# A change to a kernel

A Trainium2 kernel in Tile for eight cores. Each change is traced through the code before it is run; then its result is given, and at the end why.

## The inputs

From the reference program:

~~~python
D_MODEL = 1024
BATCH = 1
SEQ = 256
DEPTH = 2
CHUNK = 64
Q_BLOCK = 128
SSD_HEADS = 16
SSD_HEAD_DIM = 64
SSD_INNER = SSD_HEADS * SSD_HEAD_DIM
SSD_GROUPS = 2
SSD_STATE = 128
SSD_CONV = 4
SSD_CONV_DIM = SSD_INNER + 2 * SSD_GROUPS * SSD_STATE
SB_HEADS = 8
SB_HEAD_DIM = 64
SB_WIDTH = SB_HEADS * SB_HEAD_DIM
MLA_HEADS = 8
MLA_Q_RANK = 256
MLA_KV_RANK = 128
MLA_NOPE = 64
MLA_ROPE = 32
MLA_V = 64
ROPE_THETA = 10000.0
FOX_HEADS = 8
FOX_HEAD_DIM = 64
FOX_WIDTH = FOX_HEADS * FOX_HEAD_DIM
EVEN_IN = SSD_INNER + SSD_CONV_DIM + SSD_HEADS + 3 * SB_WIDTH
EVEN_OUT = SSD_INNER + SB_WIDTH
ODD_IN = MLA_Q_RANK + MLA_KV_RANK + MLA_ROPE + 3 * FOX_WIDTH + FOX_HEADS
ODD_OUT = MLA_HEADS * MLA_V + FOX_WIDTH
MOE_GROUPS = 4
MOE_EXPERTS_PER_GROUP = 4
MOE_EXPERTS = MOE_GROUPS * MOE_EXPERTS_PER_GROUP
MOE_TOP_K = 2
MOE_FF = 256
DEEPNORM_ALPHA = (2.0 * DEPTH) ** 0.25
DEEPNORM_BETA = (8.0 * DEPTH) ** -0.25
LN_EPS = 1e-5
RMS_EPS = 1e-6
N_EVEN = (DEPTH + 1) // 2
~~~

The reference program's inputs, by name, type and shape, before any split over the cores:

~~~text
x: bfloat16 [1, 256, 1024]
ev_w_in: bfloat16 [1, 1024, 4112]
ev_conv_w: bfloat16 [1, 4, 1536]
ev_conv_b: bfloat16 [1, 1536]
ev_dt_bias: bfloat16 [1, 16]
ev_a_log: bfloat16 [1, 16]
ev_d_skip: bfloat16 [1, 16]
ev_norm_g: bfloat16 [1, 1024]
ev_w_out: bfloat16 [1, 1536, 1024]
od_w_in: bfloat16 [1, 1024, 1960]
od_q_norm_g: bfloat16 [1, 256]
od_w_q_up: bfloat16 [1, 256, 768]
od_kv_norm_g: bfloat16 [1, 128]
od_w_kv_up: bfloat16 [1, 128, 1024]
od_f_bias: bfloat16 [1, 8]
od_w_out: bfloat16 [1, 1024, 1024]
ln1_g: bfloat16 [2, 1024]
ln1_b: bfloat16 [2, 1024]
ln2_g: bfloat16 [2, 1024]
ln2_b: bfloat16 [2, 1024]
moe_w_group: bfloat16 [2, 1024, 4]
moe_b_group: bfloat16 [2, 4]
moe_w_expert: bfloat16 [2, 1024, 16]
moe_b_expert: bfloat16 [2, 16]
moe_w_gate: bfloat16 [2, 16, 1024, 256]
moe_w_up: bfloat16 [2, 16, 1024, 256]
moe_w_down: bfloat16 [2, 16, 256, 1024]
~~~

## The kernel

This version passes the check below. Parts that the changes do not touch are left out, as marked.

~~~python
import math
import ml_dtypes
import numpy as np
from concourse import mybir, bass
AF = mybir.ActivationFunctionType
ALU = mybir.AluOpType
AX = mybir.AxisListType
BF = mybir.dt.bfloat16
F32 = mybir.dt.float32
RG = [list(range(8))]
NEG = -1.0e30
ALPHA = 4.0 ** 0.25
DBG = None
def input_shard_spec():
    c = ("core_a", "core_b", "hbm")
    return {
        "moe_w_gate": (None, c, None, None),
        "moe_w_up": (None, c, None, None),
        "moe_w_down": (None, c, None, None),
        "od_w_q_up": (None, None, c),
        "od_w_kv_up": (None, None, c),
    }
# ... lines 23 to 25 left out
        for ct, j in enumerate((r, 8 + r // 4, 10 + r // 4)):
# ... lines 27 to 38 left out
def kernel(tc, ins, outs):
    nc = tc.nc
    V, S, G, T = nc.vector, nc.scalar, nc.gpsimd, nc.tensor
    out = outs[0]
    sel_np, selg_np, rope_np = _consts()
    MSC = 1.0 / math.sqrt(96.0)
    d_sel, d_selg = nc.inline_tensor(sel_np, name="cst_s"), nc.inline_tensor(selg_np, name="cst_g")
    d_rope = nc.inline_tensor(rope_np, name="cst_r")
    ET = mybir.EngineType
    NOSYNC = mybir.DependencyInfo(mybir.DependencyClass.NoSync, mybir.DependencyReason.DATA)
    SYNC = mybir.DependencyInfo(mybir.DependencyClass.Sync, mybir.DependencyReason.DATA)
    def dep(a, b, info=NOSYNC):
        tc.add_manual_dep(a.ins, b.ins.name, info, reason="order")
    phase = {"pre": None, "acts": []}
    def act_set(name):
        p = S.preload_act_table_set(name)
        for a in phase["acts"]:
            dep(p, a)
        phase["pre"], phase["acts"] = p, []
    def A(o, i, func, **kw):
        r = S.activation(o, i, func, **kw)
        if phase["pre"] is not None:
            dep(r, phase["pre"])
        phase["acts"].append(r)
        return r
    opened = {}
    def mm(o, l, r, start, stop):
        q0, n = o.base_partition(), o.shape[0]
        quads = range(q0 // 32, (q0 + n + 31) // 32)
        have = opened.setdefault(o.name, {})
        first = [q for q in quads if q not in have]
        assert not first or len(first) == len(quads)
        i = T.matmul(o, lhsT=l, rhs=r, start=bool(first), stop=stop, skip_group_check=True)
        for q in quads:
            if first:
                have[q] = i
            else:
                dep(i, have[q])
        return i
    with tc.sbuf_pool(name="sb", bufs=1) as pool, tc.sbuf_pool(name="rot", bufs=2) as rot, tc.psum_pool(name="ps", bufs=7) as psp, tc.psum_pool(name="pw", bufs=1) as pwp, tc.manual_schedule(engines={ET.PE, ET.SP}):
        cnt = [0]
        def sb(shape, dt=BF, name=None):
            cnt[0] += 1
            return pool.tile(shape, dt, name=f"{name or 't'}_{cnt[0]}")
        def tmp(shape, dt, tag):
            cnt[0] += 1
            return rot.tile(shape, dt, name=f"{tag}_{cnt[0]}", tag=tag)
        def ps(shape=(128, 512), dt=F32):
            cnt[0] += 1
            return psp.tile(list(shape), dt, name=f"p_{cnt[0]}", tag="bank")
        wt = sb([128, 512], BF, "wt")
        V.memset(wt[:], 0.0)
        pwt = pwp.tile([128, 512], F32, name="pwt")
        def warm(n):
            for _ in range(n):
                T.matmul(pwt[:], lhsT=wt[:, 0:128], rhs=wt[:], start=True, stop=True, skip_group_check=True)
# ... lines 95 to 99 left out
        one_b = sb([128, 128], BF, "one_b")
        G.memset(one_b[:], 1.0)
        def mask(o, src, cmp, fill, sgn):
            G.affine_select(out=o, in_=src, pattern=[[sgn, 128]], compare_op=cmp, fill=fill, base=0, channel_multiplier=-sgn)
        cb = sb([128, 768], BF, "cb")
        ident, neg_strict, neg_causal, neg_causal_r = (cb[:, 128 * i_:128 * i_ + 128] for i_ in range(4))
        TRI = cb[:, 512:768]
# ... lines 107 to 113 left out
        NTRI = sb([128, 256], BF, "NTRI")
# ... lines 115 to 129 left out
        W = ins["ev_w_in"][0].rearrange("(k p) f -> p k f", p=128)
        wtm = sb([128, 8, 66], BF, "wtm")
        wcv = pool.tile([128, 3, 8, 128], BF, name="wcv", tag="win")
# ... lines 133 to 155 left out
        wo0y = pool.tile([128, 8, 1024], BF, name="wo0y", tag="wo")
# ... lines 157 to 159 left out
        mg, mu, md = [], [], []
        for l in range(2):
            mg.append(pool.tile([128, 2, 8, 256], BF, name=f"mg{l}", tag=f"mg{l}"))
            mu.append(pool.tile([128, 2, 8, 256], BF, name=f"mu{l}", tag=f"mu{l}"))
            md.append(pool.tile([128, 2, 2, 1024], BF, name=f"md{l}", tag=f"md{l}"))
        def load_wo0():
            wo = ins["ev_w_out"][0]
            nc.sync.dma_start(out=wo0s[:], in_=wo[1024:1536].rearrange("(k p) f -> p k f", p=64))
            load_wo0y(0)
        def load_wo0y(q):
            return nc.sync.dma_start(out=wo0y[:, 2 * q:2 * q + 2], in_=ins["ev_w_out"][0][256 * q:256 * q + 256].rearrange("(k p) f -> p k f", p=128))
        def load_router(l):
            r = [nc.sync.dma_start(out=wr[:, l, :, 0:4], in_=ins["moe_w_group"][l].rearrange("(k p) e -> p k e", p=128))]
            nc.sync.dma_start(out=wr[:, l, :, 4:20], in_=ins["moe_w_expert"][l].rearrange("(k p) e -> p k e", p=128))
            nc.sync.dma_start(out=br[:, l, 0:4], in_=ins["moe_b_group"][l:l + 1, :])
            nc.sync.dma_start(out=br[:, l, 4:20], in_=ins["moe_b_expert"][l:l + 1, :])
            return r
        def load_gu(l, es=(0, 1), part=0):
            r = []
            for e in es:
                if part in (0, 1):
                    r.append(nc.sync.dma_start(out=mg[l][:, e], in_=ins["moe_w_gate"][l, e].rearrange("(k p) f -> p k f", p=128)))
                if part in (0, 2):
                    r.append(nc.sync.dma_start(out=mu[l][:, e], in_=ins["moe_w_up"][l, e].rearrange("(k p) f -> p k f", p=128)))
            return r
        def load_md(l):
            r = []
            for e in range(2):
                r.append(nc.sync.dma_start(out=md[l][:, e], in_=ins["moe_w_down"][l, e].rearrange("(k p) f -> p k f", p=128)))
            return r
        v2 = sb([67, 128], BF, "v2")
        selg = sb([16, 2, 128], BF, "selg")
        def late_loads():
            r = []
            for n, nm in enumerate(("ln1_g", "ln1_b", "ln2_g", "ln2_b")):
                r.append(nc.sync.dma_start(out=v2[16 * n:16 * n + 16, :], in_=ins[nm][:, :].rearrange("l (k p) -> (l k) p", p=128)))
            r.append(nc.sync.dma_start(out=v2[64:66, :], in_=ins["od_q_norm_g"][0].rearrange("(k p) -> k p", p=128)))
            r.append(nc.sync.dma_start(out=v2[66:67, :], in_=ins["od_kv_norm_g"][0].rearrange("(k p) -> k p", p=128)))
            r.append(nc.sync.dma_start(out=selg[:], in_=d_selg[bass.ds(pid, 1)].rearrange("o e j m -> (o e) j m")))
            return r
# ... lines 200 to 209 left out
        def dbg(name, ap):
            if DBG == name:
                t = sb(list(ap.shape), BF, "dbg")
                V.tensor_copy(t[:], ap)
                n = 1
                for s_ in ap.shape[1:]:
                    n *= s_
                o = out.tensor if False else out[0]
                nc.sync.dma_start(out=o.flatten()[0:ap.shape[0] * n].rearrange("(p f) -> p f", f=n), in_=t[:])
                return True
        xT = sb([128, 8, 256], BF, "xT")
        for a in range(2):
            for h in range(2):
                p = ps([128, 4, 128], BF)
                for k in range(4):
                    T.transpose(p[:, k, :], xt[:, a, (4 * h + k) * 128:(4 * h + k + 1) * 128], ident)
                if h == 0:
                    V.tensor_copy(xT[:, 0:4, a * 128:a * 128 + 128], p[:])
                else:
                    A(xT[:, 4:8, a * 128:a * 128 + 128], p[:], AF.Copy)
            if a == 0:
                warm(1)
        if dbg("xT", xT[:].rearrange("p k t -> p (k t)")):
            return
        def bt(ap):
            return ap.unsqueeze(1).to_broadcast([128, 8, 32])
        def bt4(ap):
            return ap.unsqueeze(1).to_broadcast([128, 4, 32])
        def kk(tiles, k):
            return tiles[k // 4][:, k % 4, :]
        def bk(ap, n):
            return ap.unsqueeze(2).to_broadcast([128, n, 32])
        def v3(p, lo=0):
            return p[:, lo:lo + 256].rearrange("p (k t) -> p k t", t=32)
# ... lines 244 to 258 left out
        V.tensor_copy(hvf[:], pv[:, 16:20])
        def softplus_cols(xb, shape, name):
            m = sb(shape, F32, name + "m")
            V.tensor_scalar(m[:], xb, 40.0, None, op0=ALU.min)
            A(m[:], m[:], AF.Exp)
            l = sb(shape, F32, name + "l")
            A(l[:], m[:], AF.Ln, bias=1.0)
            o = sb(shape, F32, name + "o")
            V.tensor_tensor(o[:], l[:], xb, op=ALU.max)
            return o
        pcv = [ps() for _ in range(3)]
        pad = sb([128, 4, 259], BF, "pad")
        G.memset(pad[:, :, 0:3], 0.0)
        def proj(ct):
            for k in range(8):
                mm(pcv[ct][:, 0:256], wcv[:, ct, k], xT[:, k], k == 0, k == 7)
        def zlogits(p, last):
            mm(p[:, 0:256], k0[:, 0:128], q0[:], True, False)
            mm(p[:, 0:128], ident, neg_strict, False, last)
            mm(p[:, 256:384], k0[:, 128:256], q0[:, 128:256], True, False)
            mm(p[:, 256:384], ident, neg_strict, False, last)
        pz1 = ps()
        zlogits(pz1, True)
        warm(5)
        dtb = sb([128, 2, 2], F32, "dtb")
        V.tensor_tensor(dtb[:], pvv3[:, :, 64:66], hvf[:, 0:2].unsqueeze(1).to_broadcast([128, 2, 2]), op=ALU.add)
        ea = sb([128, 2], F32, "ea")
        A(ea[:], hvf[:, 2:4], AF.Exp)
        dt = softplus_cols(dtb[:], [128, 2, 2], "dt")
        da = sb([128, 2, 2], F32, "da")
        V.scalar_tensor_tensor(da[:], dt[:], -1.0, ea[:].unsqueeze(1).to_broadcast([128, 2, 2]), op0=ALU.mult, op1=ALU.mult)
        dah = sb([128, 2, 2, 2], BF, "dah")
        V.tensor_copy(dah[:, 0], da[:])
        V.tensor_tensor(dah[:, 1], da[:], dah[:, 0], op=ALU.subtract)
        zc = pool.tile([128, 384], F32, name="zc", tag="zc")
        V.tensor_scalar(zc[:], pz1[:, 0:384], 40.0, None, op0=ALU.min)
        A(zc[:], zc[:], AF.Exp)
        lz = pool.tile([128, 384], F32, name="lz", tag="lz")
        A(lz[:], zc[:], AF.Ln, bias=1.0)
        v0 = sb([128, 2, 64], BF, "v0")
        V.tensor_copy(v0[:], pvv3[:, :, 0:64])
        spz = sb([128, 384], F32, "spz")
        V.tensor_tensor(spz[:], lz[:], pz1[:, 0:384], op=ALU.max)
        sph_ = sb([128, 2, 384], BF, "sphl")
        A(sph_[:, 0], spz[:], AF.Copy)
        V.tensor_tensor(sph_[:, 1], spz[:], sph_[:, 0], op=ALU.subtract)
        pac = ps()
        for hl in range(2):
            mm(pac[:, 0:2], TRI[:, 0:128], dah[:, hl, 0, :], hl == 0, hl == 1)
        for hl in range(2):
            mm(pac[:, 2:4], TRI[:, 128:256], dah[:, hl, 0, :], False, False)
            mm(pac[:, 2:4], TRI[:, 0:128], dah[:, hl, 1, :], False, hl == 1)
        nac = sb([128, 2, 2], F32, "nac")
        V.tensor_scalar(nac[:].rearrange("p a h -> p (a h)"), pac[:, 0:4], -1.0, None, op0=ALU.mult)
        L = sb([128, 2, 384], BF, "L")
        pl = ps()
        for h in range(2):
            for hl in range(2):
                dab = [dah[:, hl, a, h:h + 1].to_broadcast([128, 128]) for a in range(2)]
                mm(pl[:, 256 * h:256 * h + 256], dab[0], TRI, h + hl == 0, False)
                mm(pl[:, 256 * h + 128:256 * h + 256], dab[1], TRI[:, 0:128], False, hl == 1)
        mm(pv[:, 0:16], v1[:], selt[:], False, True)
        mm(pv[0:64, 20:21], one_b[0:1, 0:64], rowv[:, 4:5], False, True)
        mm(pv[64:128, 20:21], one_b[0:1, 0:64], rowv[:, 5:6], False, True)
        cvc = sb([128, 21], F32, "cvc")
        V.tensor_copy(cvc[:, 0:16], pv[:, 0:16])
        V.tensor_copy(cvc[:, 20:21], pv[:, 20:21])
        diag = sb([128, 12, 128], BF, "diag")
        for k in range(4):
            G.tensor_scalar(diag[:, 4 + k, :], ident, cvc[:, 5 + k:6 + k], None, op0=ALU.mult)
            A(diag[:, 8 + k, :], ident, AF.Copy, scale=cvc[:, 10 + k:11 + k])
        proj(0)
        proj(1)
        pz2 = ps()
        zlogits(pz2, False)
        for hl in range(2):
            mm(pz2[:, 0:256], NTRI[:, 0:128], sph_[:, hl, 0:256], False, False)
            mm(pz2[:, 128:256], NTRI[:, 128:256], sph_[:, hl, 256:384], False, hl == 1)
            mm(pz2[:, 256:384], NTRI[:, 0:128], sph_[:, hl, 256:384], False, hl == 1)
        for h in range(2):
            seg = pool.tile([128, 384], F32, name=f"seg{h}", tag=("zc", "lz")[h])
            V.tensor_scalar(seg[:, 0:256], pl[:, 256 * h:256 * h + 256], nac[:, 0, h:h + 1], 0.0, op0=ALU.add, op1=ALU.min)
            V.tensor_scalar(seg[:, 256:384], pl[:, 256 * h + 128:256 * h + 256], nac[:, 1, h:h + 1], 0.0, op0=ALU.add, op1=ALU.min)
            A(L[:, h], seg[:], AF.Exp)
        wsb = sb([128, 384], BF, "wsb")
        A(wsb[:], pz2[:, 0:384], AF.Exp)
        proj(2)
        V.tensor_copy(pad[:, 2, 3:259], pcv[2][:, 0:256])
        xcv = sb([128, 256], F32, "xcv")
        V.tensor_scalar(xcv[:], pcv[0][:, 0:256], cvc[:, 3:4], None, op0=ALU.mult)
        for k in range(3):
            V.scalar_tensor_tensor(xcv[:, 3 - k:256], pcv[0][:, 0:253 + k], cvc[:, k:k + 1], xcv[:, 3 - k:256], op0=ALU.mult, op1=ALU.add)
        V.tensor_copy(pad[:, 1, 3:259], pcv[1][:, 0:256])
        psb = ps()
        psi = mm(psb[0:64, 0:256], v0[:, 0, :], wsb[:, 0:256], True, False)
        mm(psb[0:64, 128:256], v0[:, 1, :], wsb[:, 256:384], False, True)
        dep(load_wo0y(1), psi, SYNC)
        load_wo0y(2)
        load_wo0y(3)
        late_loads()
        sbo = sb([64, 256], BF, "sbo")
        V.tensor_copy(sbo[:], psb[0:64, 0:256])
        if dbg("sbo", sbo[:]):
            return
        def bcast(o, i, pat, kind, **kw):
            with tc.collective(replica_groups=RG, shared_outs=[o], sems=1) as cc:
                inc = cc.remote_dma_broadcast_einops(o, i, remote_sem=cc.sems[0], **{kind: pat}, **kw)
                cc.wait_inc(cc.sems[0], 16, acquire=[o])
        def bcasts(oi, pat, kind):
            with tc.collective(replica_groups=RG, shared_outs=[o for o, _ in oi], sems=len(oi)) as cc:
                for j, (o, i) in enumerate(oi):
                    cc.remote_dma_broadcast_einops(o, i, remote_sem=cc.sems[j], **{kind: pat})
                for j, (o, i) in enumerate(oi):
                    cc.wait_inc(cc.sems[j], 16, acquire=[o])
        sr = sb([64, 8, 32], BF, "sr")
        bcast(sr[:], sbo[:], "R p (S t) -> S p R t", "rearrange")
        act_set("silu_and_others")
        for ct in (1, 2):
            for k in range(4):
                mm(pcv[ct][:, 256:512], diag[:, ct * 4 + k, :], pad[:, ct, k:k + 256], k == 0, k == 3)
        xsT = sb([128, 256], BF, "xsT")
        o1 = A(xsT[:], xcv[:], AF.Silu, bias=cvc[:, 4:5])
        BT = sb([128, 256], BF, "BT")
        o2 = A(BT[:], pcv[1][:, 256:512], AF.Silu, bias=cvc[:, 9:10])
        dep(o2, o1)
        CT = sb([128, 256], BF, "CT")
        o3 = A(CT[:], pcv[2][:, 256:512], AF.Silu, bias=cvc[:, 14:15])
        dep(o3, o2)
        xsf = sb([128, 256], F32, "xsf")
        dep(A(xsf[:], xcv[:], AF.Silu, bias=cvc[:, 4:5]), o3)
        xsd = sb([128, 2, 128], BF, "xsd")
        pt = ps([128, 2, 128], BF)
# ... lines 391 to 407 left out
        def pos_half(h):
            for d in range(4 * h, 4 * h + 4):
                for r in range(8):
                    mm(pos[:, 32 * d:32 * d + 32], wo0s[:, r, d * 128:d * 128 + 128], sr[:, r, :], r == 0, r == 7)
        pos = ps()
        M = sb([128, 2, 384], BF, "M")
        py = ps()
# ... lines 415 to 417 left out
        for h in range(2):
            mm(py[64 * h:64 * h + 64, 0:256], xsd[:, 0, 64 * h:64 * h + 64], M[:, h, 0:256], True, False)
            mm(py[64 * h:64 * h + 64, 128:256], xsd[:, 1, 64 * h:64 * h + 64], M[:, h, 256:384], False, True)
        pos_half(0)
        pos_half(1)
        y2 = sb([128, 256], F32, "y2")
        V.scalar_tensor_tensor(y2[:], xsf[:], cvc[:, 20:21], py[:, 0:256], op0=ALU.mult, op1=ALU.add)
        yz = sb([128, 256], F32, "yz")
        yzi = V.tensor_tensor(yz[:], y2[:], sz[:], op=ALU.mult)
        if dbg("yz", yz[:]):
            return
        y3 = sb([128, 3, 256], BF, "y3")
        A(y3[:, 2], yz[:], AF.Square)
        V.tensor_scalar(y3[:, 0], yz[:], cvc[:, 15:16], None, op0=ALU.mult)
        V.scalar_tensor_tensor(y3[:, 1], yz[:], cvc[:, 15:16], y3[:, 0], op0=ALU.mult, op1=ALU.subtract)
        act_set("natural_log_exp_and_others")
        yr = sb([128, 3, 8, 32], BF, "yr")
        bcast(yr[:], y3[:], "R p c (S t) -> S p c R t", "rearrange")
        def layer_norm(pre, gcol, bcol, name, last=False):
            p = ps()
            for h in range(2):
                st = tmp([128, 4, 2, 32], BF, f"sq{h}")
                A(st[:, :, 1, :], pre[h][:], AF.Square)
                V.tensor_copy(st[:, :, 0, :], pre[h][:])
                for k in range(4):
                    mm(p[:, 0:64], o1024[:], st[:, k].rearrange("p c t -> p (c t)"), h + k == 0, h + k == 4)
            warm(3 if last else 5)
            m2 = tmp([128, 32], F32, "m2")
            A(m2[:], p[:, 0:32], AF.Square)
            var = tmp([128, 32], F32, "var")
            vi = V.tensor_tensor(var[:], p[:, 32:64], m2[:], op=ALU.subtract)
            A(var[:], var[:], AF.Ln, bias=eps[:, 0:1])
            rs = tmp([128, 32], F32, "rs")
            A(rs[:], var[:], AF.Exp, scale=-0.5)
            u, u3, xb, xf = ([tmp([128, 4, 32], dt_, f"{nm}{h}") for h in range(2)] for nm, dt_ in (("u", F32), ("u3", F32), ("xb", BF), ("xf", F32)))
            gv = [bk(vec[:, gcol + 4 * h:gcol + 4 * h + 4], 4) for h in range(2)]
            bv = [bk(vec[:, bcol + 4 * h:bcol + 4 * h + 4], 4) for h in range(2)]
            for h in (1, 0):
                dep(V.tensor_tensor(u[h][:], pre[h][:], bt4(p[:, 0:32]), op=ALU.subtract), vi)
            G.tensor_tensor(u[1][:], u[1][:], gv[1], op=ALU.mult)
            V.tensor_tensor(u[0][:], u[0][:], gv[0], op=ALU.mult)
            prev = None
            for o_, i_, w_, op_ in [(u3[h], u[h], bt4(rs[:]), ALU.mult) for h in range(2)] + [(xb[h], u3[h], bv[h], ALU.add) for h in range(2)]:
                cur = V.tensor_tensor(o_[:], i_[:], w_, op=op_)
                if prev is not None:
                    dep(cur, prev)
                prev = cur
            if last:
                return None, xb
            for h in range(2):
                V.tensor_tensor(xf[h][:], u3[h][:], bv[h], op=ALU.add)
            return xf, xb
        def lo_part(xf, xb):
            lo = [tmp([128, 4, 32], BF, f"lo{h}") for h in range(2)]
            for h in range(2):
                V.tensor_tensor(lo[h][:], xf[h][:], xb[h][:], op=ALU.subtract)
            return lo
        warm(3)
        t2 = sb([128, 8, 32], F32, "t2")
        V.scalar_tensor_tensor(t2[:], xo[:], ALPHA, v3(pos), op0=ALU.mult, op1=ALU.add)
        pss = ps()
        for r in range(8):
            arr = mm(pss[:, 0:32], o1024[:], yr[:, 2, r, :], r == 0, r == 7)
        rr = sb([128, 32], F32, "rr")
        A(rr[:], pss[:, 0:32], AF.Ln, bias=eps[:, 1:2])
        rrs = sb([128, 32], F32, "rrs")
        A(rrs[:], rr[:], AF.Exp, scale=-0.5)
        for i_ in load_gu(0, (0,)) + load_router(0) + load_gu(0, (1,), 1):
            dep(i_, arr, SYNC)
        poh = [ps(), ps()]
        def outp(h):
            for d in range(4):
                for r in range(8):
                    mm(poh[h][:, 64 * d:64 * d + 64], wo0y[:, r, (4 * h + d) * 128:(4 * h + d) * 128 + 128], yr[:, 0:2, r, :], r == 0, r == 7)
        outp(0)
        outp(1)
        pv2 = ps()
        mm(pv2[:, 0:67], v2[:], ident[0:67, 0:67], True, True)
        vec = sb([128, 67], F32, "vec")
        A(vec[:], pv2[:, 0:67], AF.Copy)
        warm(1)
        pre = []
        for h in range(2):
            po3 = poh[h][:, 0:256].rearrange("p (d c t) -> p d c t", d=4, c=2)
            t0, t1 = tmp([128, 4, 32], F32, "t0"), tmp([128, 4, 32], F32, "t1")
            pre.append(tmp([128, 4, 32], F32, f"pre{h}"))
            A(t0[:], po3[:, :, 1, :], AF.Copy)
            V.tensor_tensor(t1[:], po3[:, :, 0, :], t0[:], op=ALU.add)
            V.tensor_tensor(t1[:], t1[:], bt4(rrs[:]), op=ALU.mult)
            V.tensor_tensor(pre[h][:], t1[:], t2[:, 4 * h:4 * h + 4], op=ALU.add)
        xf, xb = layer_norm(pre, 0, 16, "l1")
        Wd = ins["od_w_in"][0].rearrange("(k p) f -> p k f", p=128)
        wsh = pool.tile([128, 8, 416], BF, name="wsh", tag="win")
        wfq = sb([128, 8, 128], BF, "wfq")
        wfv = sb([128, 8, 65], BF, "wfv")
        wqu = sb([128, 2, 128], BF, "wqu")
        wkv = sb([128, 128], BF, "wkv")
        fb = sb([1, 1], BF, "fb")
        rope = sb([128, 256], F32, "rope")
        ropo = sb([128, 32], F32, "ropo")
        def load_od():
            r = [nc.sync.dma_start(out=wsh[:], in_=Wd[:, :, 0:416])]
            r.append(nc.sync.dma_start(out=wfq[:, :, 0:64], in_=Wd[:, :, bass.ds(pid * 64 + 416, 64)]))
            nc.sync.dma_start(out=wfq[:, :, 64:128], in_=Wd[:, :, bass.ds(pid * 64 + 928, 64)])
            nc.sync.dma_start(out=wfv[:, :, 0:64], in_=Wd[:, :, bass.ds(pid * 64 + 1440, 64)])
            nc.sync.dma_start(out=wfv[:, :, 64:65], in_=Wd[:, :, bass.ds(pid * 1 + 1952, 1)])
            nc.sync.dma_start(out=wqu[:, :, 0:96], in_=ins["od_w_q_up"][0].rearrange("(k p) f -> p k f", p=128))
            nc.sync.dma_start(out=wkv[:], in_=ins["od_w_kv_up"][0])
            nc.sync.dma_start(out=fb[:], in_=ins["od_f_bias"][0:1, bass.ds(pid, 1)])
            nc.sync.dma_start(out=rope[64:128, :], in_=d_rope[:, :])
            nc.sync.dma_start(out=ropo[64:128, :], in_=d_rope[:, bass.ds(pid * 32, 32)])
            return r
        wo1b = []
        def load_wo1(h):
            if not wo1b:
                wo1b.append(pool.tile([128, 8, 1024], BF, name="wo1", tag="wo"))
            wo = ins["od_w_out"][0]
            a, c = h // 2, h % 2
            return [nc.sync.dma_start(out=wo1b[0][64 * a:64 * a + 64, 4 * c:4 * c + 4], in_=wo[512 * a + 256 * c:512 * a + 256 * c + 256].rearrange("(k p) f -> p k f", p=64))]
        def moe(l, xf, xb):
            xr = [tmp([128, 8, 4, 32], BF, f"xr{h}") for h in range(2)]
            bcasts([(xr[h][:], xb[h][:]) for h in range(2)], "R p k t -> S p R k t", "repeat")
            lo = lo_part(xf, xb)
            pl = ps()
            mm(pl[0:32, 0:20], one_b[0:1, 0:32], br[:, l, :], True, False)
            for k in range(8):
                mm(pl[0:32, 0:20], kk(xb, k), wr[:, l, k, :], False, False)
            warm(2)
            for k in range(8):
                rlast = mm(pl[0:32, 0:20], kk(lo, k), wr[:, l, k, :], False, k == 7)
            if l == 0:
                for i_ in load_gu(0, (1,), 2):
                    dep(i_, rlast, SYNC)
            lg = pl
            sc = tmp([32, 16], F32, "sc")
            V.tensor_reduce(sc[:, 0:1], lg[0:32, 0:4], axis=AX.X, op=ALU.max)
            V.tensor_scalar(sc[:, 1:2], sc[:, 0:1], -1.0, None, op0=ALU.mult)
            ge = tmp([32, 4], F32, "ge")
            A(ge[:], lg[0:32, 0:4], AF.Exp, bias=sc[:, 1:2], accum_out=sc[:, 2:3])
            pen = tmp([32, 4], F32, "pen")
            V.tensor_scalar(pen[:], lg[0:32, 0:4], sc[:, 0:1], NEG, op0=ALU.is_lt, op1=ALU.mult)
            el = tmp([32, 4, 4], F32, "el")
            V.tensor_tensor(el[:], lg[0:32, 4:20].rearrange("p (g e) -> p g e", e=4), pen[:].unsqueeze(2).to_broadcast([32, 4, 4]), op=ALU.add)
            elf = el[:].rearrange("p g e -> p (g e)")
            V.max(sc[:, 8:16], elf)
            V.tensor_scalar(sc[:, 3:4], sc[:, 8:9], -1.0, None, op0=ALU.mult)
            ee = tmp([32, 16], F32, "ee")
# ... lines 565 to 575 left out
            for e in range(2):
                for f in range(2):
# ... lines 578 to 590 left out
                    elif e == 0:
                        pgb = ps()
                        for j in range(2):
                            mm(pgb[:, 256 * j:256 * j + 256], selg[:, j, :], gr[:].rearrange("e r t -> e (r t)"), True, True)
                        A(gb[:].rearrange("p j t -> p (j t)"), pgb[:], AF.Copy)
                    sg = tmp([128, 256], BF, f"sg{e}")
                    first = A(sg[:], p[:, 0:256], AF.Silu)
                    if e + f == 0:
                        for i_ in load_md(l) + (load_od() if l == 0 else []):
                            dep(i_, first, SYNC)
                        held = (p, sg)
                        continue
                    for ff, (p_, sg_) in ((0, held), (1, (p, sg))) if e + f == 1 and e == 0 else ((f, (p, sg)),):
                        s2 = tmp([128, 256], BF, "s2")
                        V.tensor_tensor(s2[:], p_[:, 256:512], gb[:, e, :], op=ALU.mult)
                        V.tensor_tensor(hid[:, 2 * e + ff, :], sg_[:], s2[:], op=ALU.mult)
            yss, yys = [], []
            for hq in range(2):
                pp = [ps(), ps()]
                for kf in ((0, 1, 2), (3,)):
                    for q in range(2):
                        for d2 in range(2):
                            d = hq * 4 + q * 2 + d2
                            for f in kf:
                                mm(pp[q][:, 256 * d2:256 * d2 + 256], md[l][:, f // 2, f % 2, d * 128:d * 128 + 128], hid[:, f, :], f == 0, f == 3)
                for q in range(2):
                    qq = 2 * hq + q
                    ys = pool.tile([128, 8, 2, 32], BF, name=f"ys{l}{qq}", tag=f"ys{qq}")
                    yy = pool.tile([128, 8, 2, 32], BF, name=f"yy{l}{qq}", tag=f"yy{qq}")
                    dst = ys[:].rearrange("p s d t -> p d s t")
                    src = pp[q][:].rearrange("p (d s t) -> p d s t", d=2, t=32)
                    if q == 0:
                        V.tensor_copy(dst, src)
                    else:
                        A(dst, src, AF.Copy)
                    yss.append(ys)
                    yys.append(yy)
            bcasts([(yys[q][:], yss[q][:]) for q in range(4)], "R p S d t -> S p R d t", "rearrange")
            act_set("natural_log_exp_and_others")
            pre = []
            for h in range(2):
                pm = ps()
                warm(h)
                for q in range(2):
                    for r in range(8):
                        mm(pm[:, 64 * q:64 * q + 64], ident, yys[2 * h + q][:, r].rearrange("p d t -> p (d t)"), r == 0, r == 7)
                pre.append(tmp([128, 4, 32], F32, f"pre{h}"))
                yin = V.scalar_tensor_tensor(pre[h][:], xf[h][:], ALPHA, pm[:, 0:128].rearrange("p (k t) -> p k t", t=32), op0=ALU.mult, op1=ALU.add)
            warm(1)
            if l == 0:
                for i_ in load_wo1(0):
                    dep(i_, yin, SYNC)
            return layer_norm(pre, 32 + 8 * l, 48 + 8 * l, f"l2{l}", last=l == 1)
        xf, xb = moe(0, xf, xb)
# ... lines 645 to 652 left out
        bcasts([(xrs[h][:], xb[h][:]) for h in range(2)], "R p k t -> S p k R t", "repeat")
        def xrk(k):
            return xrs[k // 4][:, k % 4]
        xlo = lo_part(xf, xb)
        pc = ps()
        pkp = ps()
        for xp in (xb, xlo):
            for c in range(3):
                for k in range(8):
                    gate3 = mm(pc[:, 32 * c:32 * c + 32], wsh[:, k, c * 128:c * 128 + 128], kk(xp, k), False, xp is xlo and k == 7)
                    if xp is xb and c + k == 0:
                        for i_ in load_wo1(1):
                            dep(i_, gate3, SYNC)
        for xp in (xb, xlo):
            for k in range(8):
                mm(pkp[:, 0:32], wkp[:, k, :], kk(xp, k), False, xp is xlo and k == 7)
        sqc = sb([128, 96], BF, "sqc")
        A(sqc[:], pc[:, 0:96], AF.Square)
        ka = sb([128, 32], F32, "ka")
        V.tensor_tensor(ka[64:128], pkp[64:128, 0:32], ropo[64:128], op=ALU.mult)
        pcg = sb([128, 3, 32], F32, "pcg")
        for c in range(3):
            V.tensor_scalar(pcg[:, c, :], pc[:, 32 * c:32 * c + 32], vec[:, 64 + c:65 + c], None, op0=ALU.mult)
        pst = ps()
        for c in range(2):
            mm(pst[:, 32 * c:32 * c + 32], o256[:], sqc[:, 0:32], c == 0, False)
            mm(pst[:, 32 * c:32 * c + 32], o256[:], sqc[:, 32:64], False, True)
        mm(pst[:, 64:96], o128[:], sqc[:, 64:96], True, True)
        warm(2)
        rl = sb([128, 96], F32, "rl")
        A(rl[:], pst[:, 0:96], AF.Ln, bias=eps[:, 1:2])
        rq = sb([128, 96], F32, "rq")
        A(rq[:], rl[:], AF.Exp, scale=-0.5)
        mm(pst[64:128, 128:160], sel2[64:128, :], ka[64:128, :], False, True)
        cn = sb([128, 4, 32], F32, "cn")
        G.memset(cn[:, 3, :], 0.0)
        V.tensor_copy(cn[64:128, 3, :], pst[64:128, 128:160])
        V.tensor_tensor(cn[:, 0:3], pcg[:], rq[:].rearrange("p (c t) -> p c t", t=32), op=ALU.mult)
        cs = [sb([128, 4, 32], BF, "cs") for _ in range(2)]
        V.tensor_copy(cs[0][:], cn[:])
        V.tensor_tensor(cs[1][:], cn[:], cs[0][:], op=ALU.subtract)
        cr = [sb([128, 4, 8, 32], BF, "cr") for _ in range(2)]
        bcasts([(cr[h][:], cs[h][:]) for h in range(2)], "R p c t -> S p c R t", "repeat")
        def crv(h, c):
            return cr[h][:, c].rearrange("p r t -> p (r t)")
        pfm = ps()
        for a in range(2):
            for k in range(8):
                mm(pfm[:, 65 * a:65 * a + 65], xrk(k)[:, 4 * a:4 * a + 4, :].rearrange("p r t -> p (r t)"), wfv[:, k, :], k == 0, k == 7)
            mm(pfm[:, 65 * a + 64:65 * a + 65], one_b[0:1, :], fb[:], False, True)
        pfq = ps()
        for k in range(8):
            mm(pfq[:, 0:256], wfq[:, k], xrk(k).rearrange("p r t -> p (r t)"), k == 0, k == 7)
        fx = sb([128, 2, 1], F32, "fx")
        fm3 = pfm[:, 0:130].rearrange("p (a d) -> p a d", d=65)
        V.tensor_scalar(fx[:], fm3[:, :, 64:65], -1.0, None, op0=ALU.mult)
        sp = softplus_cols(fx[:], [128, 2, 1], "fsp")
        sph = sb([128, 2, 2, 1], BF, "sph")
        V.tensor_copy(sph[:, 0], sp[:])
        V.tensor_tensor(sph[:, 1], sp[:], sph[:, 0], op=ALU.subtract)
        fq = sb([64, 256], BF, "fq")
        V.tensor_scalar(fq[:], pfq[0:64, 0:256], 0.125, None, op0=ALU.mult)
        fk = sb([64, 256], BF, "fk")
        A(fk[:], pfq[64:128, 0:256], AF.Copy)
        fv = sb([128, 2, 64], BF, "fv")
        V.tensor_copy(fv[:], fm3[:, :, 0:64])
        pat = ps()
        def attention(q, k, v, negr, half, fcum=None):
            pr = ps()
            mm(pr[:, 0:128], q[:, 0:128], k[:, 0:128], True, False)
            mm(pr[:, 128:384], q[:, 128:256], k[:], True, False)
            if fcum is not None:
                for hl in range(2):
                    spb = [fcum[:, hl, a, 0:1].to_broadcast([128, 128]) for a in range(2)]
                    mm(pr[:, 0:128], spb[0], TRI[:, 0:128], False, False)
                    mm(pr[:, 128:384], spb[0], TRI, False, False)
                    mm(pr[:, 256:384], spb[1], TRI[:, 0:128], False, False)
            mm(pr[:, 0:128], ident, negr, False, True)
            mm(pr[:, 256:384], ident, negr, False, True)
            mx = tmp([128, 2], F32, "mx")
            V.tensor_reduce(mx[:, 1:2], pr[:, 128:384], axis=AX.X, op=ALU.max)
            V.tensor_reduce(mx[:, 0:1], pr[:, 0:128], axis=AX.X, op=ALU.max)
            nm = tmp([128, 2], F32, "nm")
            V.tensor_scalar(nm[:], mx[:], -1.0, None, op0=ALU.mult)
            yield
            e = tmp([128, 384], BF, "e")
            sm = tmp([128, 2], F32, "sm")
            A(e[:, 128:384], pr[:, 128:384], AF.Exp, bias=nm[:, 1:2], accum_out=sm[:, 1:2])
            A(e[:, 0:128], pr[:, 0:128], AF.Exp, bias=nm[:, 0:1], accum_out=sm[:, 0:1])
            rc = tmp([128, 2], F32, "rc")
            V.reciprocal(rc[:], sm[:])
            en = tmp([128, 384], BF, "en")
            V.tensor_scalar(en[:, 128:384], e[:, 128:384], rc[:, 1:2], None, op0=ALU.mult)
            V.tensor_scalar(en[:, 0:128], e[:, 0:128], rc[:, 0:1], None, op0=ALU.mult)
            yield
            pt_ = ps([128, 384], BF)
            for b_ in range(3):
                T.transpose(pt_[:, 128 * b_:128 * b_ + 128], en[:, 128 * b_:128 * b_ + 128], ident)
            et = tmp([128, 384], BF, "et")
            V.tensor_copy(et[:], pt_[:])
            o = pat[64 * half:64 * half + 64]
            mm(o[:, 0:256], v[:, 0, :], et[:, 0:256], True, False)
            mm(o[:, 128:256], v[:, 1, :], et[:, 256:384], False, True)
            yield
        fox = attention(fq, fk, fv, neg_causal_r, 1, sph)
        next(fox)
        pk = ps()
        for h in range(2):
            gate4 = mm(pk[0:64, 0:256], wkv[:, 0:64], crv(h, 2), h == 0, h == 1)
        for i_ in load_wo1(2) + load_wo1(3) + load_router(1) + load_gu(1, (0,), 1):
            dep(i_, gate4, SYNC)
        pq = ps()
        for c in range(2):
            for h in range(2):
                mm(pq[:, 0:256], wqu[:, c, :], crv(h, c), False, c + h == 2)
        pv_ = ps()
        for a in range(2):
            mm(pv_[:, 64 * a:64 * a + 64], crv(0, 2)[:, 128 * a:128 * a + 128], wkv[:, 64:128], True, True)
        mq = sb([128, 256], F32, "mq")
        mk = sb([128, 256], F32, "mk")
        A(mk[0:64], pk[0:64, 0:256], AF.Copy)
        V.tensor_tensor(mk[64:128], crv(0, 3)[64:128], crv(1, 3)[64:128], op=ALU.add)
        V.scalar_tensor_tensor(mq[64:128], pq[64:128, 0:256], MSC, rope[64:128, :], op0=ALU.mult, op1=ALU.mult)
        V.tensor_scalar(mq[0:64], pq[0:64, 0:256], MSC, None, op0=ALU.mult)
        mv = sb([128, 2, 64], BF, "mv")
        warm(3)
        mla = attention(mq, mk, mv, neg_chunk_r, 0)
        next(mla)
        A(mv[:].rearrange("p a d -> p (a d)"), pv_[:, 0:128], AF.Copy)
        next(fox)
        next(fox)
        next(mla)
        warm(3)
        next(mla)
        warm(3)
        ao = sb([128, 256], BF, "ao")
        V.tensor_copy(ao[:], pat[:, 0:256])
# ... lines 790 to 794 left out
        pre = []
# ... lines 796 to 805 left out
        xf, xb = layer_norm(pre, 8, 24, "l3")
        xf, xb = moe(1, xf, xb)
# ... lines 808 to 817 left out
        orr = [pool.tile([32, 8, 256], BF, name=f"orr{q}", tag=("wo", "mg0", "mu0", "md0")[q]) for q in range(4)]
# ... lines 819 to 822 left out
~~~

## The check

Each version is built for the chip and then run in the instruction-level simulator with its race detector on. The run must end, and the outputs must be finite and agree with the reference within bounds. A version can fail by a data race, a semaphore race, a deadlock, NaN or inf, wrong values, a read of memory that it has not written, or a refusal by the build. The simulator fills memory that was never written with NaN and refuses most reads of bytes that still belong to an earlier tile. Tile gives a tile its slot at its first write; tiles of one tag take their slots in the order in which the code first writes them, while other ready work may be reordered; a deadlock over slots is found when the kernel is built.

## Change 1, to the kernel above

~~~diff
--- before.py
+++ after.py
@@ -227,8 +227,6 @@
                     V.tensor_copy(xT[:, 0:4, a * 128:a * 128 + 128], p[:])
                 else:
                     A(xT[:, 4:8, a * 128:a * 128 + 128], p[:], AF.Copy)
-            if a == 0:
-                warm(1)
         if dbg("xT", xT[:].rearrange("p k t -> p (k t)")):
             return
         def bt(ap):
@@ -279,7 +277,7 @@
             mm(p[:, 256:384], ident, neg_strict, False, last)
         pz1 = ps()
         zlogits(pz1, True)
-        warm(5)
+        proj(0)
         dtb = sb([128, 2, 2], F32, "dtb")
         V.tensor_tensor(dtb[:], pvv3[:, :, 64:66], hvf[:, 0:2].unsqueeze(1).to_broadcast([128, 2, 2]), op=ALU.add)
         ea = sb([128, 2], F32, "ea")
@@ -301,7 +299,7 @@
         V.tensor_tensor(spz[:], lz[:], pz1[:, 0:384], op=ALU.max)
         sph_ = sb([128, 2, 384], BF, "sphl")
         A(sph_[:, 0], spz[:], AF.Copy)
-        V.tensor_tensor(sph_[:, 1], spz[:], sph_[:, 0], op=ALU.subtract)
+        sphlo = V.tensor_tensor(sph_[:, 1], spz[:], sph_[:, 0], op=ALU.subtract)
         pac = ps()
         for hl in range(2):
             mm(pac[:, 0:2], TRI[:, 0:128], dah[:, hl, 0, :], hl == 0, hl == 1)
@@ -327,7 +325,6 @@
         for k in range(4):
             G.tensor_scalar(diag[:, 4 + k, :], ident, cvc[:, 5 + k:6 + k], None, op0=ALU.mult)
             A(diag[:, 8 + k, :], ident, AF.Copy, scale=cvc[:, 10 + k:11 + k])
-        proj(0)
         proj(1)
         pz2 = ps()
         zlogits(pz2, False)
@@ -337,7 +334,8 @@
             mm(pz2[:, 256:384], NTRI[:, 0:128], sph_[:, hl, 256:384], False, hl == 1)
         for h in range(2):
             seg = pool.tile([128, 384], F32, name=f"seg{h}", tag=("zc", "lz")[h])
-            V.tensor_scalar(seg[:, 0:256], pl[:, 256 * h:256 * h + 256], nac[:, 0, h:h + 1], 0.0, op0=ALU.add, op1=ALU.min)
+            sgi = V.tensor_scalar(seg[:, 0:256], pl[:, 256 * h:256 * h + 256], nac[:, 0, h:h + 1], 0.0, op0=ALU.add, op1=ALU.min)
+            dep(sgi, sphlo)
             V.tensor_scalar(seg[:, 256:384], pl[:, 256 * h + 128:256 * h + 256], nac[:, 1, h:h + 1], 0.0, op0=ALU.add, op1=ALU.min)
             A(L[:, h], seg[:], AF.Exp)
         wsb = sb([128, 384], BF, "wsb")
@@ -353,9 +351,6 @@
         psi = mm(psb[0:64, 0:256], v0[:, 0, :], wsb[:, 0:256], True, False)
         mm(psb[0:64, 128:256], v0[:, 1, :], wsb[:, 256:384], False, True)
         dep(load_wo0y(1), psi, SYNC)
-        load_wo0y(2)
-        load_wo0y(3)
-        late_loads()
         sbo = sb([64, 256], BF, "sbo")
         V.tensor_copy(sbo[:], psb[0:64, 0:256])
         if dbg("sbo", sbo[:]):
@@ -375,7 +370,10 @@
         act_set("silu_and_others")
         for ct in (1, 2):
             for k in range(4):
-                mm(pcv[ct][:, 256:512], diag[:, ct * 4 + k, :], pad[:, ct, k:k + 256], k == 0, k == 3)
+                cvi = mm(pcv[ct][:, 256:512], diag[:, ct * 4 + k, :], pad[:, ct, k:k + 256], k == 0, k == 3)
+        dep(load_wo0y(2), cvi, SYNC)
+        load_wo0y(3)
+        late_loads()
         xsT = sb([128, 256], BF, "xsT")
         o1 = A(xsT[:], xcv[:], AF.Silu, bias=cvc[:, 4:5])
         BT = sb([128, 256], BF, "BT")
@@ -433,15 +431,17 @@
         act_set("natural_log_exp_and_others")
         yr = sb([128, 3, 8, 32], BF, "yr")
         bcast(yr[:], y3[:], "R p c (S t) -> S p c R t", "rearrange")
-        def layer_norm(pre, gcol, bcol, name, last=False):
+        def layer_norm(pre, gcol, bcol, name, last=False, after=None, nw=5):
             p = ps()
             for h in range(2):
                 st = tmp([128, 4, 2, 32], BF, f"sq{h}")
-                A(st[:, :, 1, :], pre[h][:], AF.Square)
+                sqi = A(st[:, :, 1, :], pre[h][:], AF.Square)
+                if after is not None:
+                    dep(sqi, after)
                 V.tensor_copy(st[:, :, 0, :], pre[h][:])
                 for k in range(4):
                     mm(p[:, 0:64], o1024[:], st[:, k].rearrange("p c t -> p (c t)"), h + k == 0, h + k == 4)
-            warm(3 if last else 5)
+            warm(3 if last else nw)
             m2 = tmp([128, 32], F32, "m2")
             A(m2[:], p[:, 0:32], AF.Square)
             var = tmp([128, 32], F32, "var")
@@ -486,9 +486,10 @@
             dep(i_, arr, SYNC)
         poh = [ps(), ps()]
         def outp(h):
-            for d in range(4):
-                for r in range(8):
-                    mm(poh[h][:, 64 * d:64 * d + 64], wo0y[:, r, (4 * h + d) * 128:(4 * h + d) * 128 + 128], yr[:, 0:2, r, :], r == 0, r == 7)
+            for rs_ in (range(6), range(6, 8)):
+                for d in range(4):
+                    for r in rs_:
+                        mm(poh[h][:, 64 * d:64 * d + 64], wo0y[:, r, (4 * h + d) * 128:(4 * h + d) * 128 + 128], yr[:, 0:2, r, :], r == 0, r == 7)
         outp(0)
         outp(1)
         pv2 = ps()
@@ -501,11 +502,11 @@
             po3 = poh[h][:, 0:256].rearrange("p (d c t) -> p d c t", d=4, c=2)
             t0, t1 = tmp([128, 4, 32], F32, "t0"), tmp([128, 4, 32], F32, "t1")
             pre.append(tmp([128, 4, 32], F32, f"pre{h}"))
-            A(t0[:], po3[:, :, 1, :], AF.Copy)
+            t0i = A(t0[:], po3[:, :, 1, :], AF.Copy)
             V.tensor_tensor(t1[:], po3[:, :, 0, :], t0[:], op=ALU.add)
             V.tensor_tensor(t1[:], t1[:], bt4(rrs[:]), op=ALU.mult)
             V.tensor_tensor(pre[h][:], t1[:], t2[:, 4 * h:4 * h + 4], op=ALU.add)
-        xf, xb = layer_norm(pre, 0, 16, "l1")
+        xf, xb = layer_norm(pre, 0, 16, "l1", after=t0i, nw=7)
         Wd = ins["od_w_in"][0].rearrange("(k p) f -> p k f", p=128)
         wsh = pool.tile([128, 8, 416], BF, name="wsh", tag="win")
         wfq = sb([128, 8, 128], BF, "wfq")
@@ -546,7 +547,7 @@
             for k in range(8):
                 rlast = mm(pl[0:32, 0:20], kk(lo, k), wr[:, l, k, :], False, k == 7)
             if l == 0:
-                for i_ in load_gu(0, (1,), 2):
+                for i_ in load_gu(0, (1,), 2) + load_md(0):
                     dep(i_, rlast, SYNC)
             lg = pl
             sc = tmp([32, 16], F32, "sc")
@@ -596,7 +597,7 @@
                     sg = tmp([128, 256], BF, f"sg{e}")
                     first = A(sg[:], p[:, 0:256], AF.Silu)
                     if e + f == 0:
-                        for i_ in load_md(l) + (load_od() if l == 0 else []):
+                        for i_ in load_od() if l == 0 else load_md(l):
                             dep(i_, first, SYNC)
                         held = (p, sg)
                         continue
@@ -606,23 +607,33 @@
                         V.tensor_tensor(hid[:, 2 * e + ff, :], sg_[:], s2[:], op=ALU.mult)
             yss, yys = [], []
             for hq in range(2):
-                pp = [ps(), ps()]
+                nb = 2 * hq + 2
+                pp = [ps() for _ in range(nb)]
+                def dst_(i):
+                    return pp[i // 2][:, 256 * (i % 2):256 * (i % 2) + 256] if hq == 0 else pp[i][:, 0:256]
                 for kf in ((0, 1, 2), (3,)):
-                    for q in range(2):
-                        for d2 in range(2):
-                            d = hq * 4 + q * 2 + d2
-                            for f in kf:
-                                mm(pp[q][:, 256 * d2:256 * d2 + 256], md[l][:, f // 2, f % 2, d * 128:d * 128 + 128], hid[:, f, :], f == 0, f == 3)
+                    for i in range(4):
+                        d = hq * 4 + i
+                        for f in kf:
+                            mm(dst_(i), md[l][:, f // 2, f % 2, d * 128:d * 128 + 128], hid[:, f, :], f == 0, f == 3)
                 for q in range(2):
                     qq = 2 * hq + q
                     ys = pool.tile([128, 8, 2, 32], BF, name=f"ys{l}{qq}", tag=f"ys{qq}")
                     yy = pool.tile([128, 8, 2, 32], BF, name=f"yy{l}{qq}", tag=f"yy{qq}")
-                    dst = ys[:].rearrange("p s d t -> p d s t")
-                    src = pp[q][:].rearrange("p (d s t) -> p d s t", d=2, t=32)
-                    if q == 0:
-                        V.tensor_copy(dst, src)
+                    if hq == 0:
+                        dst = ys[:].rearrange("p s d t -> p d s t")
+                        src = pp[q][:].rearrange("p (d s t) -> p d s t", d=2, t=32)
+                        if q == 0:
+                            V.tensor_copy(dst, src)
+                        else:
+                            A(dst, src, AF.Copy)
                     else:
-                        A(dst, src, AF.Copy)
+                        for d2 in range(2):
+                            src = pp[2 * q + d2][:, 0:256].rearrange("p (s t) -> p s t", t=32)
+                            if d2 == 0:
+                                V.tensor_copy(ys[:, :, d2, :], src)
+                            else:
+                                A(ys[:, :, d2, :], src, AF.Copy)
                     yss.append(ys)
                     yys.append(yy)
             bcasts([(yys[q][:], yss[q][:]) for q in range(4)], "R p S d t -> S p R d t", "rearrange")
@@ -678,12 +689,21 @@
             mm(pst[:, 32 * c:32 * c + 32], o256[:], sqc[:, 0:32], c == 0, False)
             mm(pst[:, 32 * c:32 * c + 32], o256[:], sqc[:, 32:64], False, True)
         mm(pst[:, 64:96], o128[:], sqc[:, 64:96], True, True)
-        warm(2)
+        pfm = ps()
+        def fm_half(a):
+            for k in range(8):
+                mm(pfm[:, 65 * a:65 * a + 65], xrk(k)[:, 4 * a:4 * a + 4, :].rearrange("p r t -> p (r t)"), wfv[:, k, :], k == 0, k == 7)
+            mm(pfm[:, 65 * a + 64:65 * a + 65], one_b[0:1, :], fb[:], False, True)
+        fm_half(0)
         rl = sb([128, 96], F32, "rl")
         A(rl[:], pst[:, 0:96], AF.Ln, bias=eps[:, 1:2])
         rq = sb([128, 96], F32, "rq")
         A(rq[:], rl[:], AF.Exp, scale=-0.5)
         mm(pst[64:128, 128:160], sel2[64:128, :], ka[64:128, :], False, True)
+        fm_half(1)
+        pfq = ps()
+        for k in range(8):
+            mm(pfq[:, 0:256], wfq[:, k], xrk(k).rearrange("p r t -> p (r t)"), k == 0, k == 7)
         cn = sb([128, 4, 32], F32, "cn")
         G.memset(cn[:, 3, :], 0.0)
         V.tensor_copy(cn[64:128, 3, :], pst[64:128, 128:160])
@@ -695,14 +715,6 @@
         bcasts([(cr[h][:], cs[h][:]) for h in range(2)], "R p c t -> S p c R t", "repeat")
         def crv(h, c):
             return cr[h][:, c].rearrange("p r t -> p (r t)")
-        pfm = ps()
-        for a in range(2):
-            for k in range(8):
-                mm(pfm[:, 65 * a:65 * a + 65], xrk(k)[:, 4 * a:4 * a + 4, :].rearrange("p r t -> p (r t)"), wfv[:, k, :], k == 0, k == 7)
-            mm(pfm[:, 65 * a + 64:65 * a + 65], one_b[0:1, :], fb[:], False, True)
-        pfq = ps()
-        for k in range(8):
-            mm(pfq[:, 0:256], wfq[:, k], xrk(k).rearrange("p r t -> p (r t)"), k == 0, k == 7)
         fx = sb([128, 2, 1], F32, "fx")
         fm3 = pfm[:, 0:130].rearrange("p (a d) -> p a d", d=65)
         V.tensor_scalar(fx[:], fm3[:, :, 64:65], -1.0, None, op0=ALU.mult)
@@ -710,10 +722,10 @@
         sph = sb([128, 2, 2, 1], BF, "sph")
         V.tensor_copy(sph[:, 0], sp[:])
         V.tensor_tensor(sph[:, 1], sp[:], sph[:, 0], op=ALU.subtract)
+        fk = sb([64, 256], BF, "fk")
+        A(fk[:], pfq[64:128, 0:256], AF.Copy)
         fq = sb([64, 256], BF, "fq")
         V.tensor_scalar(fq[:], pfq[0:64, 0:256], 0.125, None, op0=ALU.mult)
-        fk = sb([64, 256], BF, "fk")
-        A(fk[:], pfq[64:128, 0:256], AF.Copy)
         fv = sb([128, 2, 64], BF, "fv")
         V.tensor_copy(fv[:], fm3[:, :, 0:64])
         pat = ps()
@@ -730,15 +742,16 @@
             mm(pr[:, 0:128], ident, negr, False, True)
             mm(pr[:, 256:384], ident, negr, False, True)
             mx = tmp([128, 2], F32, "mx")
-            V.tensor_reduce(mx[:, 1:2], pr[:, 128:384], axis=AX.X, op=ALU.max)
-            V.tensor_reduce(mx[:, 0:1], pr[:, 0:128], axis=AX.X, op=ALU.max)
-            nm = tmp([128, 2], F32, "nm")
-            V.tensor_scalar(nm[:], mx[:], -1.0, None, op0=ALU.mult)
+            V.tensor_reduce(mx[:, 1:2], pr[:, 128:384], axis=AX.X, op=ALU.max, negate=True)
+            V.tensor_reduce(mx[:, 0:1], pr[:, 0:128], axis=AX.X, op=ALU.max, negate=True)
             yield
             e = tmp([128, 384], BF, "e")
             sm = tmp([128, 2], F32, "sm")
-            A(e[:, 128:384], pr[:, 128:384], AF.Exp, bias=nm[:, 1:2], accum_out=sm[:, 1:2])
-            A(e[:, 0:128], pr[:, 0:128], AF.Exp, bias=nm[:, 0:1], accum_out=sm[:, 0:1])
+            ei = A(e[:, 128:384], pr[:, 128:384], AF.Exp, bias=mx[:, 1:2], accum_out=sm[:, 1:2])
+            A(e[:, 0:128], pr[:, 0:128], AF.Exp, bias=mx[:, 0:1], accum_out=sm[:, 0:1])
+            if fcum is not None:
+                dep(ei, mki)
+                dep(ei, mqi)
             rc = tmp([128, 2], F32, "rc")
             V.reciprocal(rc[:], sm[:])
             en = tmp([128, 384], BF, "en")
@@ -770,12 +783,12 @@
             mm(pv_[:, 64 * a:64 * a + 64], crv(0, 2)[:, 128 * a:128 * a + 128], wkv[:, 64:128], True, True)
         mq = sb([128, 256], F32, "mq")
         mk = sb([128, 256], F32, "mk")
-        A(mk[0:64], pk[0:64, 0:256], AF.Copy)
-        V.tensor_tensor(mk[64:128], crv(0, 3)[64:128], crv(1, 3)[64:128], op=ALU.add)
+        mki = A(mk[0:64], pk[0:64, 0:256], AF.Copy)
+        G.tensor_tensor(mk[64:128], crv(0, 3)[64:128], crv(1, 3)[64:128], op=ALU.add)
         V.scalar_tensor_tensor(mq[64:128], pq[64:128, 0:256], MSC, rope[64:128, :], op0=ALU.mult, op1=ALU.mult)
-        V.tensor_scalar(mq[0:64], pq[0:64, 0:256], MSC, None, op0=ALU.mult)
+        mqi = A(mq[0:64], pq[0:64, 0:256], AF.Copy, scale=MSC)
         mv = sb([128, 2, 64], BF, "mv")
-        warm(3)
+        warm(1)
         mla = attention(mq, mk, mv, neg_chunk_r, 0)
         next(mla)
         A(mv[:].rearrange("p a d -> p (a d)"), pv_[:, 0:128], AF.Copy)
~~~

### Trace

1. Hunks in diff order.
 - `warm(1)` in the xT loop goes (bank `pwt`).
 - `warm(5)` becomes `proj(0)`, so `pcv[0]` (tag "bank") is first written before `pac` and `pl`.
 - `sphlo` is named, and both `sgi` get `dep(sgi, sphlo)` (tags zc, lz).
 - The old `proj(0)` goes.
 - `load_wo0y(2)`, `load_wo0y(3)` and `late_loads()` move behind the conv matmuls, gated on `cvi` (wo0y, v2, selg).
 - `layer_norm` gains `after` and `nw`; the l1 call passes `t0i` and 7.
 - `outp` splits r into 0..5 and 6..7 (banks `poh`).
 - `load_md(0)` moves to the `rlast` gate; `load_od` or `load_md(1)` stays at `first`.
 - The down projection uses 2 banks at hq=0 and 4 at hq=1, with new copies into `ys`.
 - `pfm` and `pfq` matmuls move ahead of the `cr` broadcast; `warm(2)` goes.
 - `fk` and `fq` swap; `negate=True` replaces `nm`; `ei` gets two deps.
 - `mk[64:128]` goes to GpSimd, `mq[0:64]` to ScalarE; `warm(3)` becomes `warm(1)`.

2. Warm matmuls. `pwt` is written by `warm` and read nowhere in the printed code, and it owns its pool. No printed wait is carried by the removed calls. Closed.

3. `proj(0)` early: can the seven "bank" slots lock? PE keeps program order: pz1, pcv0, pac, pl, the late `pv` matmuls, pcv1, pz2, pcv2, psb. At the first write of `pl`, `pv` must stay, because `mm(pv[:, 0:16]...` comes after it; pcv0 stays, and so does pl. `pz1` ends with the `spz` op, which needs only Exp and Ln of zc. `pac` ends at `nac`. The bank behind `pvv3` ends at `dtb` and `v0`. None of those readers needs a later matmul. Lines 244 to 258 are left out, so an additional z bank may be held: pv, pcv0, pl and z still make four of seven. At pcv1, the set {pv or freed, pcv0, pl, z} is again small. `wcv` and `xT` are written by loads and copies traced earlier; proj uses the same names. Closed by the forced-live count of four.

4. `dep(sgi, sphlo)`: can it form a cycle with the zc and lz slots? seg0 needs zc's last reader (the Ln) and seg1 needs lz's last reader (`spz`). `sphlo` reads spz and `sph_[:, 0]`, both earlier. Nothing on sphlo's path reads seg. Both are VectorE instructions, so the NoSync edge is only an order. Acyclic.

5. Moved loads. On SP the order becomes wo0y(1) waiting on `psi`, then wo0y(2) waiting on `cvi`, then wo0y(3), then late loads. `cvi` is the ct=2, k=3 matmul; it needs `diag`, `pad[:, 2]` and pcv[2]. `pad` comes from GpSimd and VectorE writes and `diag` from cvc; neither needs a load after it on SP. First printed readers: `wo0y` in `outp`, `v2` in `mm(pv2[:, 0:67], v2[:]...`, `selg` in moe. All are traced after the new positions, so the dependencies exist. Lines 391 to 407 are left out; no printed line suggests a reader of v2 there. No cycle on SP is visible.

6. `layer_norm(after=t0i)`: `t0i` holds the h=1 copy. The h=0 Square now follows it on ScalarE. That copy reads `poh[1]`, complete after `outp(1)`, and writes the second slot of tag t0 (bufs=2). It does not depend on any Square. The l3 and moe calls get the defaults. Fine.

7. `outp` split: does interleaving lose partial sums? For h=0 the first matmul is d=0, r=0, with `start=bool(first)` true on all four quadrants; it clears the bank's bits. d=0, r=1..5 add. d=1, r=0 has start False on columns 64:128, whose bits are clear, so it overwrites; r=1..5 add. d=3 does the same on 192:256. The second pass, r=6 and 7, finds all bits set and adds. The Trainium skill's PSUM page states that a matmul without the first flag adds where the bit is set and overwrites where it is clear, and that two groups open at once in the same bank × quadrant cannot both set that flag. Only one start is issued per tile. Every (d, r) pair runs once. The sum is right.

8. Loads in moe. l=0: `rlast` gates mu[0] expert 1 and md[0]; `first` gates `load_od`. l=1: the expression `load_od() if l == 0 else load_md(l)` gives md[1]. Each md is loaded exactly once, before its down matmuls. `wsh` takes tag win after wcv, whose last readers are proj matmuls long past. Good.

9. Down projection. hq=0: i=0..3 go to pp[0] columns 0 and 256, then pp[1] columns 0 and 256, d=i. f=0,1,2 for each, then f=3. The first matmul into each bank starts; i=1 finds clear bits and overwrites, and f=3 adds. hq=1: pp[0..3], columns 0:256, d=4+i, each with its own start. Names come from `cnt`, so `opened` treats all six as new.
 Copies: q=0 reads pp[0], pp[1] into `ys[:, :, 0, :]` and `ys[:, :, 1, :]`; q=1 reads pp[2], pp[3]. The old map was d=hq*4+2q+d2, and 4+(2q+d2) equals it. Source is [128, 8, 32] and so is the destination. VectorE and ScalarE read different banks and write disjoint bytes of `ys`.

10. Slots there: at hq=1, two hq=0 banks plus four make six; one more can be a gate bank. The gate banks, `pgb` and `pl` are released by vector and scalar reads that do not need the down matmuls. hq=0 banks are released by copies into ys0 and ys1, whose previous tiles were sent in layer 0. Then `pm` and the layer-norm bank need the hq=1 copies, which also need no later matmul. No lock. Lines 565 to 575 and 578 to 590 are left out; the printed part shows no bank held across the down projection.

11. `pfm`/`pfq` early. Inputs: `xrk` reads xrs, broadcast before; `wfv`, `wfq`, `fb` come from `load_od` in moe(0). Could PE waiting on xrs hang the eight cores? Each core's xrs send reads only its own `xb`, before these matmuls. Banks: pc, pkp, pst, pfm, pfq are five, and earlier ones are released without PE. In pfm, a=0 k=0 starts; columns 65:130 have clear bits and overwrite at k=0 of a=1. The sel2 matmul into pst between the halves touches another bank, and follows the `rl` read of pst as before. Later pat, pr, pk, pq, pv_, the second pr and pt_ total seven at most once pfm and pfq are copied out by fx, fv, fk and fq, which precede or do not depend on those matmuls. Closed.

12. `negate=True`: mx then holds minus the maximum, and the bias `mx[:, 1:2]` replaces -max. With max 3 the bias is -3 either way. The Trainium skill does not say whether reduce takes that keyword; this is a residual build risk. Tag mx has two slots for fox and mla, each read after its yield, so no slot is taken early.

13. `dep(ei, mki)` and `dep(ei, mqi)`: are the names bound? The first `next(fox)` stops at the first yield, above these lines. The second comes after `mki` and `mqi` are assigned. mla has fcum None and skips them. Cycle test: mki needs pk, mqi needs pq; both matmul groups precede the fox transposes in PE order and need only `cr`. `ei` feeds only later PE work. The mla score matmuls need mq and mk, not ei. Acyclic.

14. Engine moves. `G.tensor_tensor(mk[64:128]...` reads two bf16 SBUF tiles and writes fp32 SBUF; the Trainium skill forbids GpSimd PSUM, and none is present. `cr` is acquired by the broadcast wait and written before. `mqi` scales by an immediate on ScalarE from pq partitions 0 to 63, while VectorE reads 64 to 127: different quadrants of one bank, which the PSUM page lists as clean. The mla matmuls take all three writers as producers.

15. No fault was found on any printed line. The riskiest new access is the four-bank down projection read into `ys`, closed by `pp[2 * q + d2]` matching `d = hq * 4 + i`. What remains is the unshown keyword `negate` and slots in left-out lines. The forecast is that the version passes.

Verdict before the run: it passes the check (chance of passing: 88 in 100).

### Result

The version passed the check.

## Why change 1 passed

A near version deadlocked:

~~~text
concourse.bass_interp.DeadlockException: Deadlock detected!
Core 0, ins I-1189, InstTensorScalarPtr from kernel.py::726 deadlocked waiting for instruction I-1191, InstActivation from kernel.py::59 to start in instruction I-1189
Core 0, ins I-1191, InstActivation from kernel.py::59 deadlocked waiting for instruction I-1189, InstTensorScalarPtr from kernel.py::726 to complete in instruction I-1191
Core 0, ins I-1196, InstMatmult from kernel.py::71 deadlocked waiting for instruction I-1189, InstTensorScalarPtr from kernel.py::726 to complete in instruction I-1196
[cut]
~~~

From that version to this one:

~~~diff
--- before.py
+++ after.py
@@ -723,8 +723,8 @@
         V.tensor_copy(sph[:, 0], sp[:])
         V.tensor_tensor(sph[:, 1], sp[:], sph[:, 0], op=ALU.subtract)
+        fk = sb([64, 256], BF, "fk")
+        A(fk[:], pfq[64:128, 0:256], AF.Copy)
         fq = sb([64, 256], BF, "fq")
-        fqi = V.tensor_scalar(fq[:], pfq[0:64, 0:256], 0.125, None, op0=ALU.mult)
-        fk = sb([64, 256], BF, "fk")
-        dep(fqi, A(fk[:], pfq[64:128, 0:256], AF.Copy))
+        V.tensor_scalar(fq[:], pfq[0:64, 0:256], 0.125, None, op0=ALU.mult)
         fv = sb([128, 2, 64], BF, "fv")
         V.tensor_copy(fv[:], fm3[:, :, 0:64])
~~~

`fk` and `fq` read one PSUM tile, `pfq`, from ScalarE and VectorE. Tile's documented rule, borne out by the message, serializes any same-bank pair of two engines within a tensor; here the earlier-written access goes first, although partitions 0 to 63 and 64 to 127 are different quadrants.

In the near version `fqi` was written first, so the Copy into `fk` had to wait for it. `dep(fqi, A(fk[:], pfq[64:128, 0:256], AF.Copy))` then made `fqi` wait for that later Copy. The message shows both edges: I-1189 (InstTensorScalarPtr) waits for I-1191 (InstActivation) "to start", which is the manual edge, and I-1191 waits for I-1189 "to complete", which is the bank edge. I-1196, likely the first fox score matmul reading `fq`, only queues behind them.

This version writes `A(fk[:], pfq[64:128, 0:256], AF.Copy)` first and drops the manual edge, so the bank rule alone gives Copy, then `fq`. Deciding rule: a manual edge must not oppose the order that tracing already imposes. The near version was not run on a chip.

The trace in hindsight. The trace never tested the place of the near failure: step 1 lists "`fk` and `fq` swap" and no later step returns to it. Step 11 only counts their copies as releasing `pfq`. Step 13 did the right kind of cycle test, on `dep(ei, mki)` and `dep(ei, mqi)`, and steps 4 and 6 did it for `sphlo` and `t0i`; each of those edges points to an instruction traced earlier (`ei` is created only at the second `next(fox)`, after `mki` and `mqi`).

Step 14 falls short twice. Its "all three writers" is a miscount: `mq` and `mk` have four writing instructions, on three engines. It also clears the two reads of `pq` by quadrants alone, as if they could overlap; Tile orders that same-bank pair too, the VectorE read before `mqi`, and no manual edge opposes that order. Recounted: seven later banks in step 11, six down-projection banks in steps 9 and 10.

The run settles step 12's doubt whether the builder takes `negate=True`. Steps 3, 5 and 10 leaned on left-out lines; the pass answers their slot and load doubts for the build and simulator.

To carry over. When two engines read one PSUM tile and a manual dependency is added or their order changed, check that the edge points to the access written earlier, since Tile already orders the same-bank pair.
